# A change to a kernel

A Trainium2 kernel in Tile for eight cores. Each change is traced through the code before it is run; then its result is given, and at the end why.

## The inputs

From the reference program:

~~~python
D_MODEL = 1024
BATCH = 1
SEQ = 512
DEPTH = 2
GRID_W = 64
CTX_LEN = 256
N_MIXERS = 2
N_HEADS = 8
KV_HEADS = 2
GROUP = N_HEADS // KV_HEADS
HEAD_DIM = D_MODEL // N_HEADS
Q_DIM = N_HEADS * HEAD_DIM
KV_DIM = KV_HEADS * HEAD_DIM
AXIS_DIM = HEAD_DIM // 2
AXIS_PAIRS = AXIS_DIM // 2
ROPE_THETA = 10000.0
Q_BLOCK = 128
ATTN_SCALE = 1.0 / math.sqrt(HEAD_DIM)
POOL_WINDOWS = (2, 4, 8, 16)
POOL_GROUPS = len(POOL_WINDOWS)
POOL_CH = D_MODEL // POOL_GROUPS
D_FF = 2816
CONV_W = 3
N_MOD = 6
EPS = 1e-6
kernel_name = "hybrid_attn_pool_convffn_diffusion_trunk"
_drawn_inputs = setup_float32
def setup_float32(seed: int = 0) -> dict:
    key = jax.random.key(0)
    ks = jax.random.split(key, 32)
    f32 = jnp.float32
    n_attn = (DEPTH + N_MIXERS - 1) // N_MIXERS
    n_pool = DEPTH // N_MIXERS
    nrm = lambda k, shape, s: jax.random.normal(k, shape, f32) * s
    gain = lambda k, shape: 1.0 + 0.05 * jax.random.normal(k, shape, f32)
    return {
        "x": nrm(ks[0], (BATCH, SEQ, D_MODEL), 1.0),
        "c": nrm(ks[1], (BATCH, D_MODEL), 1.0),
        "ctx": nrm(ks[2], (BATCH, CTX_LEN, D_MODEL), 1.0),
        "c_ctx": nrm(ks[3], (D_MODEL,), 1.0),
        "w_mod": nrm(ks[4], (DEPTH, D_MODEL, N_MOD * D_MODEL), 0.5 * D_MODEL ** -0.5),
        "b_mod": nrm(ks[5], (DEPTH, N_MOD * D_MODEL), 0.02),
        "g_pre_mix": gain(ks[6], (DEPTH, D_MODEL)),
        "g_post_mix": gain(ks[7], (DEPTH, D_MODEL)),
        "g_pre_ffn": gain(ks[8], (DEPTH, D_MODEL)),
        "g_post_ffn": gain(ks[9], (DEPTH, D_MODEL)),
        "w_qkv": nrm(ks[10], (n_attn, D_MODEL, Q_DIM + 2 * KV_DIM), D_MODEL ** -0.5),
        "g_q": gain(ks[11], (n_attn, HEAD_DIM)),
        "g_k": gain(ks[12], (n_attn, HEAD_DIM)),
        "w_o": nrm(ks[13], (n_attn, Q_DIM, D_MODEL), Q_DIM ** -0.5),
        "w_pool": nrm(ks[14], (n_pool, POOL_GROUPS, POOL_CH, POOL_CH), POOL_CH ** -0.5),
        "b_pool": nrm(ks[15], (n_pool, POOL_GROUPS, POOL_CH), 0.02),
        "pool_scale": gain(ks[16], (n_pool, D_MODEL)),
        "w_up": nrm(ks[17], (DEPTH, D_MODEL, 2 * D_FF), D_MODEL ** -0.5),
        "conv_w": nrm(ks[18], (DEPTH, CONV_W, D_FF), CONV_W ** -0.5),
        "conv_b": nrm(ks[19], (DEPTH, D_FF), 0.02),
        "w_down": nrm(ks[20], (DEPTH, D_FF, D_MODEL), D_FF ** -0.5),
    }
def setup_float32(seed=0):
    import zlib
    import numpy as np
    out = dict(_drawn_inputs(seed))
    spreads = {}
    factors = {'g_pre_mix': 3.556,
     'g_post_mix': 2.795,
     'g_post_ffn': 2.804,
     'g_q': 8.0,
     'g_k': 8.0,
     'b_pool': 8.0,
     'pool_scale': 4.211,
     'conv_b': 8.0}
    for name, (base, spread) in spreads.items():
        noise = np.random.default_rng([zlib.crc32(name.encode()), seed]).standard_normal(out[name].shape)
        drawn = base * np.exp(spread * noise) if base else spread * noise
        out[name] = __import__('jax').numpy.asarray(drawn.astype(out[name].dtype))
    for name, factor in factors.items():
        out[name] = (out[name] * factor).astype(out[name].dtype)
    return out
def setup_inputs():
    return {k: jnp.asarray(v).astype(jnp.bfloat16) for k, v in setup_float32(0).items()}
~~~

## The kernel

This version passes the check below.

~~~python
import math
import ml_dtypes
import numpy as np
import concourse.bass as bass
from concourse import mybir
A = mybir.ActivationFunctionType
O = mybir.AluOpType
X = mybir.AxisListType
BF = mybir.dt.bfloat16
F16 = mybir.dt.float16
F32 = mybir.dt.float32
ALL = ("core_a", "core_b", "hbm")
RG = [list(range(8))]
EPS = 1e-6
SCALE = 1.0 / math.sqrt(128.0)
INFLIGHT = 4
WARM_A, WARM_B, WARM_C = 6, 5, 3
FFM = [(0, 128), (128, 128), (256, 96)]
def input_shard_spec():
    return {
        "x": (None, ALL, None),
        "ctx": (None, ALL, None),
        "c": (None, ALL),
        "c_ctx": (ALL,),
        "w_mod": (None, ALL, None),
        "conv_w": (None, None, ALL),
        "conv_b": (None, ALL),
    }
def _tables():
    inv = 10000.0 ** (-np.arange(32, dtype=np.float64) / 32)
    t = np.arange(512)
    ang = np.stack([(t // 64)[:, None] * inv, (t % 64)[:, None] * inv], axis=1)
    cos, sin = np.cos(ang), np.sin(ang)
    C = np.stack([cos, cos], axis=2).reshape(512, 128)
    S = np.stack([-sin, sin], axis=2).reshape(512, 128)
    rope = np.zeros((8, 128, 2, 96), np.float32)
    rope[:, :, 0, 64:] = 1.0
    for r in range(8):
        rope[r, :, 0, :64] = C[r * 64:(r + 1) * 64].T
        rope[r, :, 1, :64] = S[r * 64:(r + 1) * 64].T
    own = np.zeros((8, 128, 2, 4, 64), np.float32)
    halo = np.zeros((8, 128, 4, 64), np.float32)
    for r in range(8):
        for g, w in enumerate((2, 4, 8, 16)):
            for u in range(64):
                tt = r * 64 + u
                lo, hi = max(0, tt - w // 2), min(512, tt + w - w // 2)
                for s in range(lo, hi):
                    v = 1.0 / (hi - lo) - (1.0 if s == tt else 0.0)
                    rs, us = s // 64, s % 64
                    if rs == r:
                        own[r, us, 0, g, u] = v
                        own[r, 64 + us, 1, g, u] = v
                    elif us < 8:
                        halo[r, rs * 8 + us, g, u] = v
                    else:
                        halo[r, 64 + rs * 8 + us - 56, g, u] = v
    band = np.concatenate([own.reshape(8, 128, 512), halo.reshape(8, 128, 256)], axis=2)
    return rope, band.astype(np.float16)
def _consts16():
    ident = np.eye(128)
    perm = np.zeros((128, 128))
    for d in range(128):
        perm[d ^ 32, d] = 1.0
    p = np.arange(128)
    comb = (p[:, None] % 64 == p[None, :] % 64) / 1024.0
    combc = (p[:, None] % 32 == p[None, :] % 32) / 1024.0
    return np.concatenate([ident, perm, comb, combc], axis=1).astype(np.float16)
def kernel(tc, ins, outs):
    nc = tc.nc
    out = outs[0]
    V, S, G, T, SP = nc.vector, nc.scalar, nc.gpsimd, nc.tensor, nc.sync
    rope_np, band_np = _tables()
    rope_d = nc.inline_tensor(rope_np, name="rope_tab")
    band_d = nc.inline_tensor(band_np, name="band_tab")
    c16_d = nc.inline_tensor(_consts16(), name="c16_tab")
    pid = SP.partition_id()
    SYNC = mybir.DependencyInfo(mybir.DependencyClass.Sync, mybir.DependencyReason.DATA)
    with (
        tc.sbuf_pool(name="sb", bufs=1) as sb,
        tc.sbuf_pool(name="wk", bufs=1) as wk,
        tc.psum_pool(name="pp", bufs=1) as pp,
        tc.manual_schedule(),
    ):
        def bank(name):
            return pp.tile([128, 512], F32, name=name, tag="b", bufs=8)
        recent = []
        gates = []
        def gate(i):
            gates.append(i)
        def wload(dst, src):
            i = SP.dma_start(out=dst, in_=src)
            if len(recent) >= INFLIGHT:
                tc.add_manual_dep(i.ins, recent[-INFLIGHT].ins.name, SYNC, reason="bounded prefetch")
            while gates:
                tc.add_manual_dep(i.ins, gates.pop().ins.name, SYNC, reason="after the exchange")
            recent.append(i)
        cc = sb.tile([128, 2], BF, name="cc")
        S.dma_start(out=cc[:, 0:1], in_=ins["c"].rearrange("o p -> p o"))
        S.preload_act_table_set("natural_log_exp_and_others")
        eps = sb.tile([128, 1], F32, name="eps")
        V.memset(eps[:], EPS)
        zero = sb.tile([128, 1], F32, name="zero")
        V.memset(zero[:], 0.0)
        onesb = sb.tile([128, 128], BF, name="onesb")
        V.memset(onesb[:], 1.0)
        mean = sb.tile([128, 128], BF, name="mean")
        V.memset(mean[:], 1.0 / 128)
        warm = sb.tile([128, 512], BF, name="warm")
        V.memset(warm[:], 0.0)
        def warmup(n, b=None):
            b = bank("pw") if b is None else b
            for _ in range(n):
                T.matmul(b[:], warm[:, 0:128], warm[:], start=True, stop=True)
        xf = sb.tile([128, 512], BF, name="xf")
        cf = sb.tile([64, 512], BF, name="cf")
        wm0 = sb.tile([128, 6144], BF, name="wm0", tag="wm")
        c16 = sb.tile([128, 4, 128], F16, name="c16")
        SP.dma_start(out=cc[:, 1:2], in_=ins["c_ctx"][:].unsqueeze(1))
        wload(wm0[:, 0:1024], ins["w_mod"][0, :, 0:1024])
        wload(wm0[:, 1024:2048], ins["w_mod"][0, :, 1024:2048])
        S.dma_start(out=xf[0:64, :], in_=ins["x"][0, :, 0:512])
        SP.dma_start(out=xf[64:128, :], in_=ins["x"][0, :, 512:1024])
        S.dma_start(out=c16[:], in_=c16_d[:, :].rearrange("p (k f) -> p k f", k=4))
        SP.dma_start(out=cf[0:32, :], in_=ins["ctx"][0, :, 0:512])
        S.dma_start(out=cf[32:64, :], in_=ins["ctx"][0, :, 512:1024])
        pa = sb.tile([114, 128], BF, name="pa")
        pb = sb.tile([56, 128], BF, name="pb")
        cv = sb.tile([8, 352], BF, name="cv")
        brow = sb.tile([1, 1024], BF, name="brow")
        G.dma_start(out=pa[0:96, :], in_=ins["b_mod"].rearrange("l (k p) -> (l k) p", p=128))
        G.dma_start(out=pa[96:112, :], in_=ins["g_pre_mix"].rearrange("l (k p) -> (l k) p", p=128))
        G.dma_start(out=pa[112:113, :], in_=ins["g_q"][:, :])
        G.dma_start(out=pa[113:114, :], in_=ins["g_k"][:, :])
        wkv = sb.tile([128, 8, 512], BF, name="wkv", tag="wkv")
        wq = [sb.tile([128, 8, 512], BF, name=f"wq{hq}", tag=f"wdn10{hq}") for hq in range(2)]
        wq_r = ins["w_qkv"][0].rearrange("(j p) n -> p j n", p=128)
        def load_qkv():
            for q in range(1, 4):
                wload(wkv[:, 2 * q:2 * q + 2, :], wq_r[:, 2 * q:2 * q + 2, 1024:1536])
            SP.dma_start(out=rope[:], in_=rope_d[bass.ds(pid, 1)].rearrange("o p c t -> (o p) c t"))
            for hq in range(2):
                for q in range(4):
                    wload(wq[hq][:, 2 * q:2 * q + 2, :], wq_r[:, 2 * q:2 * q + 2, hq * 512:(hq + 1) * 512])
        def load_mod0():
            for q in range(4):
                wload(wm0[:, 2048 + q * 1024:3072 + q * 1024], ins["w_mod"][0, :, 2048 + q * 1024:3072 + q * 1024])
        wload(wkv[:, 0:2, :], wq_r[:, 0:2, 1024:1536])
        rope = sb.tile([128, 2, 96], F32, name="rope")
        band = sb.tile([128, 768], F16, name="band")
        wo = sb.tile([128, 8, 1024], BF, name="wo", tag="bigB")
        wup = [None] * 2
        wdn = [[None] * 3 for l in range(2)]
        wm1 = sb.tile([128, 6144], BF, name="wm1", tag="wm")
        wpl = sb.tile([128, 4, 2, 256], BF, name="wpl")
        def load_wo():
            wo_r = ins["w_o"][0].rearrange("(j p) n -> p j n", p=128)
            for q in range(8):
                wload(wo[:, q, :], wo_r[:, q, :])
        def load_pool():
            for g in range(0, 4, 2):
                wload(wpl[:, g:g + 2], ins["w_pool"][0, g:g + 2].rearrange("g (k p) e -> p g k e", p=128))
            SP.dma_start(out=band[:], in_=band_d[bass.ds(pid, 1)].rearrange("o p f -> (o p) f"))
        def load_mod1(qs):
            for q in qs:
                wload(wm1[:, q * 1024:(q + 1) * 1024], ins["w_mod"][1, :, q * 1024:(q + 1) * 1024])
        def load_up(l, qs=range(2)):
            wup[l] = wup[l] or sb.tile([128, 8, 2, 352], BF, name=f"wup{l}", tag="wup")
            r = ins["w_up"][l].rearrange("(j p) n -> p j n", p=128)
            for q in qs:
                for hv in range(2):
                    wload(wup[l][:, 4 * q:4 * q + 4, hv, :], r[:, 4 * q:4 * q + 4, bass.ds(pid * 352 + hv * 2816, 352)])
        def load_dn(l, m, qs=range(8)):
            r = ins["w_down"][l].rearrange("(r k) n -> k r n", k=352)
            o, n = FFM[m]
            tag = f"wdn{l}{m}" if l == 0 else ("bigA", "bigB", "wdn00")[m]
            if wdn[l][m]:
                t = None
            elif tag == "bigA":
                t = [sb.tile([128, 4, 1024], BF, name=f"wdn{l}{m}{i}", tag=f"wdn10{i}") for i in range(2)]
            else:
                w = sb.tile([128, 8, 1024], BF, name=f"wdn{l}{m}", tag=tag)
                t = [w[:, 0:4, :], w[:, 4:8, :]]
            wdn[l][m] = wdn[l][m] or t
            t = wdn[l][m]
            for q in qs:
                wload(t[q // 4][0:n, q % 4, :], r[o:o + n, q, :])
        ident, perm = c16[:, 0, :], c16[:, 1, :]
        cmb = sb.tile([128, 2, 128], F32, name="cmb")
        comb, combc = cmb[:, 0, :], cmb[:, 1, :]
        def rstd(dst, ms, bias=eps):
            n = dst.shape[0]
            S.activation(dst, ms, A.Ln, bias=bias[0:n, :])
            S.activation(dst, dst, A.Exp, scale=-0.5, bias=zero[0:n, :])
        def rstd_sqrt(dst, ms, bias=eps):
            S.activation(dst, ms, A.Sqrt, bias=bias[0:dst.shape[0], :])
            V.reciprocal(dst, dst)
        nothing = lambda *a: None
        def gather(dst, src, pattern):
            with tc.collective(replica_groups=RG, shared_outs=[dst], sems=1) as col:
                (recv,) = col.sems
                inc = col.remote_dma_broadcast_einops(dst, src, remote_sem=recv, repeat=pattern)
                col.wait_inc(recv, inc, acquire=[dst])
        pw = bank("pw")
        warmup(8, pw)
        sc = sb.tile([128, 2], F16, name="sc")
        e1 = sb.tile([128, 2], F32, name="e1")
        S.activation(e1[:], cc[:], A.Exp, scale=-1.0)
        V.tensor_scalar(e1[:], e1[:], 1.0, None, O.add)
        V.reciprocal(e1[:], e1[:])
        V.tensor_tensor(sc[:], e1[:], cc[:], O.mult)
        pm = bank("pm")
        for kj in range(16):
            T.matmul(pm[:, kj * 2:kj * 2 + 2], wm0[:, kj * 128:(kj + 1) * 128], sc[:], start=True, stop=True)
        mp = sb.tile([128, 32], F32, name="mp")
        gate(V.tensor_copy(mp[:], pm[:, 0:32]))
        load_qkv()
        ma = sb.tile([128, 8, 32], F32, name="ma")
        gather(ma[:], mp[:], "R p f -> S p R f")
        for i, n in enumerate(("g_post_mix", "g_pre_ffn", "g_post_ffn")):
            G.dma_start(out=pb[i * 16:(i + 1) * 16, :], in_=ins[n].rearrange("l (k p) -> (l k) p", p=128))
        G.dma_start(out=pb[48:56, :], in_=ins["pool_scale"].rearrange("l (k p) -> (l k) p", p=128))
        G.dma_start(out=cv[0:6, :], in_=ins["conv_w"].rearrange("l j f -> (l j) f"))
        G.dma_start(out=cv[6:8, :], in_=ins["conv_b"][:, :])
        G.dma_start(out=brow[:], in_=ins["b_pool"].rearrange("l g e -> l (g e)"))
        junkA = wk.tile([128, 512], BF, name="junkA")
        junkV = wk.tile([128, 512], BF, name="junkV")
        V.tensor_copy(cmb[:], c16[:, 2:4, :])
        r0 = sb.tile([128, 1], F32, name="r0")
        rc = sb.tile([64, 1], F32, name="rc")
        s2 = sb.tile([128, 1], F32, name="s2")
        sy = sb.tile([128, 1], F32, name="sy")
        ssc = sb.tile([64, 1], F32, name="ssc")
        ptp = bank("ptp")
        T.matmul(ptp[:, 0:114], pa[:], ident[0:114, 0:114], start=True, stop=True)
        S.activation(junkA[:], xf[:], A.Square, accum_out=sy[:])
        S.activation(junkA[0:64, :], cf[:], A.Square, accum_out=ssc[:])
        pst, pstc = bank("pst"), bank("pstc")
        T.matmul(pst[:, 0:1], comb, sy[:], start=True, stop=True)
        T.matmul(pstc[0:64, 0:1], combc[0:64, 0:64], ssc[:], start=True, stop=True)
        pcol = sb.tile([128, 114], F32, name="pcol")
        V.tensor_copy(pcol[:], ptp[:, 0:114])
        rstd(r0[:], pst[:, 0:1])
        bmod = pcol[:, 0:96].rearrange("p (l k j) -> p l k j", l=2, k=6)
        gpre = pcol[:, 96:112].rearrange("p (l j) -> p l j", l=2)
        m1 = sb.tile([128, 2, 8, 2], F32, name="m1")
        V.tensor_reduce(m1[:].rearrange("p k j v -> p (k j v)"), ma[:].rearrange("p r f -> p f r"), X.X, O.add)
        V.tensor_tensor(m1[:], m1[:], bmod[:, 0, 0:2, :].unsqueeze(3).to_broadcast([128, 2, 8, 2]), O.add)
        Gm = sb.tile([128, 2, 8], F32, name="Gm")
        V.scalar_tensor_tensor(Gm[:].rearrange("p v j -> p j v"), m1[:, 1, :, :], 1.0,
                               gpre[:, 0, :].unsqueeze(2).to_broadcast([128, 8, 2]), O.add, O.mult)
        def diag_of(r, n, name):
            d = wk.tile([128, 128], F16, name=name, tag=name)
            V.tensor_scalar(d[0:n, 0:n], ident[0:n, 0:n], r, None, O.mult)
            return d
        def transposed(b, src, n, d):
            for i in range(4):
                T.matmul(b[:, i * n:(i + 1) * n], src[0:n, i * 128:(i + 1) * 128], d[0:n, 0:n], start=True, stop=True)
        dx = diag_of(r0[:], 128, "dx")
        rstd(rc[:], pstc[0:64, 0:1])
        dc = diag_of(rc[:], 64, "dc")
        bx, bc = bank("bx"), bank("bc")
        transposed(bx, xf, 128, dx)
        transposed(bc, cf, 64, dc)
        warmup(WARM_A, pw)
        hT = sb.tile([128, 8, 96], F16, name="hT")
        t1 = wk.tile([128, 512], F32, name="t1", tag="t1")
        t2 = wk.tile([128, 512], F32, name="t2", tag="t2")
        for v, b, nt, o, t in ((0, bx, 64, 0, t1), (1, bc, 32, 64, t2)):
            n = 4 * nt * 2
            tv = t[:, 0:n].rearrange("p (h i t) -> p h i t", h=2, i=4)
            gb = Gm[:, v, :].rearrange("p (h i) -> p h i", h=2).unsqueeze(3).to_broadcast([128, 2, 4, nt])
            V.tensor_tensor(tv, b[:, 0:n].rearrange("p (i h t) -> p h i t", i=4, h=2), gb, O.mult)
            V.tensor_tensor(hT[:, :, o:o + nt], t[:, 0:n].rearrange("p (j t) -> p j t", j=8),
                            m1[:, 0, :, v].unsqueeze(2).to_broadcast([128, 8, nt]), O.add)
        nsx0 = sb.tile([128, 1], F32, name="nsx0")
        V.tensor_scalar(nsx0[:], pst[:, 0:1], -1.0, None, O.mult)
        bex0 = sb.tile([128, 1], F32, name="bex0")
        V.tensor_scalar(bex0[:], pst[:, 0:1], EPS, None, O.add)
        gq, gk = pcol[:, 112:113], pcol[:, 113:114]
        kown = sb.tile([128, 2, 96], F16, name="kown")
        vown = sb.tile([96, 256], BF, name="vown")
        kall = sb.tile([128, 8, 2, 96], F16, name="kall")
        vall = sb.tile([96, 8, 256], BF, name="vall")
        pk, pv_ = bank("pk"), bank("pv")
        for g in range(2):
            for j in range(8):
                T.matmul(pk[:, g * 96:(g + 1) * 96], wkv[:, j, g * 128:(g + 1) * 128], hT[:, j, :],
                         start=(j == 0), stop=(j == 7))
        rawk = wk.tile([128, 192], F16, name="rawk")
        V.tensor_scalar(rawk[:], pk[:, 0:192], gk, None, O.mult)
        sqk = wk.tile([128, 192], BF, name="sqk")
        S.activation(sqk[:], pk[:, 0:192], A.Square)
        psq = [bank("psq0"), bank("psq1")]
        def q_mm(heads):
            for h in heads:
                for j in range(8):
                    T.matmul(psq[h // 4][:, h % 4 * 64:h % 4 * 64 + 64], wq[h // 4][:, j, h % 4 * 128:h % 4 * 128 + 128],
                             hT[:, j, 0:64], start=(j == 0), stop=(j == 7))
        pkp, pko = bank("pkp"), bank("pko")
        for j in range(8):
            T.matmul(pv_[0:96, 0:256], hT[:, j, :], wkv[:, j, 256:512], start=(j == 0), stop=(j == 7))
        T.matmul(pkp[:, 0:192], perm, rawk[:], start=True, stop=True)
        T.matmul(pko[:, 0:192], mean[:], sqk[:], start=True, stop=True)
        q_mm(range(4))
        rsk = wk.tile([128, 192], F32, name="rsk")
        rstd(rsk[:], pko[:, 0:192])
        def rope_mul(t, src, which, nh, tt):
            V.tensor_tensor(t[:, 0:nh * tt].rearrange("p (h t) -> p h t", h=nh), src.rearrange("p (h t) -> p h t", h=nh),
                            rope[:, which, 0:tt].unsqueeze(1).to_broadcast([128, nh, tt]), O.mult)
        rope_mul(t1, rawk[:], 0, 2, 96)
        rope_mul(t2, pkp[:, 0:192], 1, 2, 96)
        V.tensor_tensor(t1[:, 0:192], t1[:, 0:192], t2[:, 0:192], O.add)
        S.copy(vown[:], pv_[0:96, 0:256])
        gqs = sb.tile([128, 1], F32, name="gqs")
        gate(V.tensor_tensor(kown[:].rearrange("p g t -> p (g t)"), t1[:, 0:192], rsk[:], O.mult))
        with tc.collective(replica_groups=RG, shared_outs=[kall[:], vall[:]], sems=2) as col:
            ks, vs = col.sems
            inc = col.remote_dma_broadcast_einops(kall[:], kown[:], remote_sem=ks, repeat="R p g t -> S p R g t")
            col.wait_inc(ks, inc, acquire=[kall[:]])
            inc = col.remote_dma_broadcast_einops(vall[:], vown[:], remote_sem=vs, repeat="R p f -> S p R f")
            col.wait_inc(vs, inc, acquire=[vall[:]])
        load_mod0()
        load_wo()
        load_up(0)
        load_dn(0, 0, range(6))
        V.tensor_scalar(gqs[:], gq, SCALE, None, O.mult)
        q16 = [sb.tile([128, 4, 64], F16, name=f"q16{i}") for i in range(2)]
        rq = [sb.tile([128, 2], F32, name=f"rq{i}") for i in range(2)]
        nrq = [sb.tile([128, 2], F32, name=f"nrq{i}") for i in range(2)]
        raws, pqps, sqqs = {}, {}, {}
        def q_perm(i):
            rawq = raws[i] = wk.tile([128, 256], F16, name="rawq", tag="rawq", bufs=2)
            V.tensor_scalar(rawq[:], psq[i][:, 0:256], gqs[:], None, O.mult)
            pqps[i] = bank("pqp")
            T.matmul(pqps[i][:, 0:256], perm, rawq[:], start=True, stop=True)
        def q_sq(i):
            sqq = sqqs[i] = wk.tile([128, 256], BF, name="sqq", tag="sqq", bufs=2)
            S.activation(sqq[:], psq[i][:, 0:256], A.Square)
        def q_rms(i):
            pqs = bank("pqs")
            for qt in range(2):
                T.matmul(pqs[:, qt:qt + 1], sqqs[i][:, qt * 128:(qt + 1) * 128], mean[:, 0:1], start=True, stop=True)
            rstd(rq[i][:], pqs[:, 0:2])
        def q_rope(i):
            rope_mul(t1, raws[i][:], 0, 4, 64)
            rope_mul(t2, pqps[i][:, 0:256], 1, 4, 64)
            V.tensor_tensor(q16[i][:].rearrange("p h t -> p (h t)"), t1[:, 0:256], t2[:, 0:256], O.add)
        def q_neg(i):
            V.tensor_scalar(nrq[i][:], rq[i][:], -1.0, None, O.mult)
        q_perm(0)
        q_sq(0)
        q_rms(0)
        q_rope(0)
        q_neg(0)
        pt2 = bank("pt2")
        T.matmul(pt2[:, 0:56], pb[:], ident[0:56, 0:56], start=True, stop=True)
        for m, (o, n) in enumerate(FFM):
            T.matmul(pt2[0:n, 64 + m * 8:72 + m * 8], cv[:, o:o + n], ident[0:8, 0:8], start=True, stop=True)
        pco2 = sb.tile([128, 56], F32, name="pco2")
        S.copy(pco2[:], pt2[:, 0:56])
        cvc = sb.tile([128, 3, 8], F32, name="cvc")
        S.copy(cvc[:, 0:2, :], pt2[:, 64:80].rearrange("p (m k) -> p m k", m=2))
        S.copy(cvc[0:96, 2, :], pt2[0:96, 80:88])
        gvec = pco2[:, 0:48].rearrange("p (n l j) -> p n l j", n=3, l=2)
        pscol = pco2[:, 48:56]
        ma2 = sb.tile([128, 8, 32], F32, name="ma2")
        pm2 = []
        def mod0_mm():
            pm2.append(bank("pm2"))
            for kj in range(32):
                T.matmul(pm2[0][:, kj:kj + 1], wm0[:, 2048 + kj * 128:2048 + (kj + 1) * 128], sc[:, 0:1], start=True, stop=True)
        def mod0_exchange():
            mp2 = sb.tile([128, 32], F32, name="mp2")
            S.copy(mp2[:], pm2[0][:, 0:32])
            gather(ma2[:], mp2[:], "R p f -> S p R f")
        def diag8(eng, col_ap, name):
            dd = wk.tile([128, 8, 128], F16, name="dd" + name, tag="ddp" if eng is G else "dd")
            eng.tensor_tensor(dd[:], ident.unsqueeze(1).to_broadcast([128, 8, 128]),
                              col_ap.unsqueeze(2).to_broadcast([128, 8, 128]), O.mult)
            return dd
        ddps = diag8(G, pscol, "ps")
        nbs, sms, Ps, sbk, dps, pTs, oTs = {}, {}, {}, {}, {}, {}, {}
        def scores(qt):
            sbk[qt] = (bank("sa"), bank("sb"))
            for hh in range(2):
                T.matmul(sbk[qt][hh][:, 0:384], q16[qt // 2][:, qt % 2 * 2:qt % 2 * 2 + 2, :], kall[:, 4 * hh:4 * hh + 4, qt // 2, :],
                         start=True, stop=True)
        def rowmax(qt, other=None, before_nb=None):
            steps = inv_sum(other) if other is not None else iter(())
            m = wk.tile([128, 2], F32, name="mx", tag="mx", bufs=4)
            for hh in range(2):
                V.tensor_reduce(m[:, hh:hh + 1], sbk[qt][hh][:, 0:384], X.X, O.max)
                next(steps, None)
            if before_nb:
                before_nb()
            n = wk.tile([128, 1], F32, name="nb", tag="nb", bufs=4)
            V.scalar_tensor_tensor(n[:], m[:, 0:1], m[:, 1:2], nrq[qt // 2][:, qt % 2:qt % 2 + 1], O.max, O.mult)
            nbs[qt] = n
            next(steps, None)
        def expo(qt):
            s = wk.tile([128, 2], F32, name="sm", tag="sm", bufs=4)
            p = wk.tile([128, 768], F16, name="P", tag="P", bufs=3)
            for hh in range(2):
                S.activation(p[:, hh * 384:(hh + 1) * 384], sbk[qt][hh][:, 0:384], A.Exp, scale=rq[qt // 2][:, qt % 2:qt % 2 + 1],
                             bias=nbs[qt][:], accum_out=s[:, hh:hh + 1])
            Ps[qt], sms[qt] = p, s
        def inv_sum(qt):
            s = sms[qt]
            ss = wk.tile([128, 1], F32, name="ss", tag="ss", bufs=2)
            V.tensor_tensor(ss[:], s[:, 0:1], s[:, 1:2], O.add)
            yield
            V.reciprocal(ss[:], ss[:])
            yield
            dps[qt] = wk.tile([128, 128], F16, name="dp", tag="dp", bufs=3)
            V.tensor_scalar(dps[qt][:], ident, ss[:], None, O.mult)
            yield
        pTb, pos = {}, {}
        def transp_mm(qt, nwarm=0):
            pTb[qt] = (bank("pt0"), bank("pt1"))
            if nwarm:
                warmup(nwarm, pTb[qt][0])
            for r in range(8):
                T.matmul(pTb[qt][r // 4][0:96, r % 4 * 128:(r % 4 + 1) * 128], Ps[qt][:, r * 96:(r + 1) * 96], dps[qt][:],
                         start=True, stop=True)
            pTs[qt] = [wk.tile([96, 4, 128], F16, name="pT", tag=f"pT{hh}", bufs=2) for hh in range(2)]
        def transp_ev(qt, hh):
            src = pTb[qt][hh][0:96, :].rearrange("p (r t) -> p r t", r=4)
            S.copy(pTs[qt][hh][:], src) if hh == 0 else V.tensor_copy(pTs[qt][hh][:], src)
        def pv_mm(qt):
            g = qt // 2
            po = bank("po")
            for r in range(8):
                T.matmul(po[:, 0:128], vall[:, r, g * 128:(g + 1) * 128], pTs[qt][r // 4][:, r % 4, :],
                         start=(r == 0), stop=(r == 7))
            pos[qt] = po
        def oT_of(qt):
            oTs[qt] = wk.tile([128, 2, 64], F16, name="oT", tag="oT", bufs=2)
            return oTs[qt][:].rearrange("p h t -> p (h t)")
        def o_ev(qt):
            S.copy(oT_of(qt), pos[qt][:, 0:128])
        def wo_part(qt):
            for cb in range(2):
                for hh in range(2):
                    for hf in range(2):
                        c0 = hf * 512 + cb * 256
                        T.matmul(psy[cb][hf * 64:(hf + 1) * 64, 0:256], oTs[qt][:, hh, :], wo[:, 2 * qt + hh, c0:c0 + 256],
                                 start=(qt == 0 and hh == 0), stop=(qt == 3 and hh == 1), tile_position=(0, 64 * hf))
        scores(0)
        q_mm(range(4, 8))
        scores(1)
        rowmax(0)
        expo(0)
        q_perm(1)
        q_sq(1)
        rowmax(1)
        expo(1)
        q_rope(1)
        warmup(3)
        q_rms(1)
        warmup(3)
        scores(2)
        scores(3)
        mod0_mm()
        rowmax(2, 0, lambda: q_neg(1))
        transp_mm(0, 3)
        expo(2)
        mod0_exchange()
        rowmax(3, 1)
        transp_ev(0, 0)
        transp_ev(0, 1)
        transp_mm(1, 2)
        expo(3)
        pv_mm(0)
        transp_ev(1, 0)
        for _ in inv_sum(2):
            pass
        transp_ev(1, 1)
        transp_mm(2, 1)
        o_ev(0)
        for _ in inv_sum(3):
            pass
        transp_ev(2, 0)
        transp_ev(2, 1)
        pv_mm(1)
        transp_mm(3)
        psy = [bank("psyA"), bank("psyB")]
        wo_part(0)
        transp_ev(3, 0)
        transp_ev(3, 1)
        m2 = sb.tile([128, 4, 8], F32, name="m2")
        V.tensor_reduce(m2[:].rearrange("p k j -> p (k j)"), ma2[:].rearrange("p r f -> p f r"), X.X, O.add)
        V.tensor_tensor(m2[:], m2[:], bmod[:, 0, 2:6, :], O.add)
        gg = sb.tile([128, 4, 8], F32, name="gg")
        V.tensor_tensor(gg[:, 0, :], m2[:, 0, :], gvec[:, 0, 0, :], O.mult)
        ddm0 = diag8(V, gg[:, 0, :], "m0")
        o_ev(1)
        pv_mm(2)
        wo_part(1)
        o_ev(2)
        pv_mm(3)
        o_ev(3)
        wo_part(2)
        def row_mm(dd, name):
            b = bank("row" + name)
            for h in range(2):
                T.matmul(b[h * 64:(h + 1) * 64, :], onesb[:, 0:64], dd[:, 4 * h:4 * h + 4, :], start=True, stop=True,
                         tile_position=(0, 64 * h))
            return b
        def row_of(dd, name, eng=None):
            b = row_mm(dd, name)
            r = sb.tile([128, 512], F32, name="row" + name, tag="row" + name[0], bufs=1)
            V.tensor_copy(r[:], b[:]) if eng is V else S.copy(r[:], b[:])
            return r
        rowm0 = row_of(ddm0, "m0", V)
        wo_part(3)
        V.tensor_tensor(gg[:, 1, :], m2[:, 3, :], gvec[:, 2, 0, :], O.mult)
        Gf0 = sb.tile([128, 8], F32, name="Gf0")
        V.scalar_tensor_tensor(Gf0[:], m2[:, 2, :], 1.0, gvec[:, 1, 0, :], O.add, O.mult)
        COLS = (slice(0, 256), slice(256, 512))
        def post(ps, ggrow, x, nsx, bex, apart, fill, mid=None, lnexp=False):
            t = wk.tile([128, 512], BF, name="tp", tag="t2")
            syy, sxt, stt = (wk.tile([128, 2], F32, name=n, tag=n, bufs=2) for n in ("syy", "sxt", "stt"))
            def dots(c, k):
                V.scalar_tensor_tensor(junkV[:, c], t[:, c], 2.0, x[:, c], O.mult, O.mult, accum_out=sxt[:, k:k + 1])
                S.activation(junkA[:, c], t[:, c], A.Square, accum_out=stt[:, k:k + 1])
            for cb, c in enumerate(COLS):
                S.activation(junkA[:, c], ps[cb][:, 0:256], A.Square, accum_out=syy[:, cb:cb + 1])
                V.tensor_tensor(t[:, c], ps[cb][:, 0:256], ggrow[:, c], O.mult)
                if apart:
                    dots(c, cb)
            if not apart:
                dots(slice(0, 512), 0)
            st, st2, st3 = bank("st"), bank("st2"), bank("st3")
            def sums(k):
                T.matmul(st[:, 0:1], comb, syy[:, k:k + 1], start=(k == 0), stop=(k == 1))
            def sums2(k, last):
                T.matmul(st2[:, 0:1], comb, sxt[:, k:k + 1], start=(k == 0), stop=last)
                T.matmul(st3[:, 0:1], comb, stt[:, k:k + 1], start=(k == 0), stop=last)
            fill = fill or [nothing] * 4
            sums(0)
            fill[0](None if apart else ps[0])
            if apart:
                sums2(0, False)
            fill[1](ps[0])
            sums(1)
            fill[2](ps[0])
            sums2(1 if apart else 0, True)
            fill[3](ps[0])
            ry = wk.tile([128, 1], F32, name="ry", tag="ry", bufs=2)
            inv = rstd if lnexp else rstd_sqrt
            inv(ry[:], st[:, 0:1], eps)
            if mid:
                mid(t, ry)
            u = wk.tile([128, 1], F32, name="u", tag="u", bufs=2)
            V.tensor_scalar(u[:], st3[:, 0:1], ry[:], st2[:, 0:1], O.mult, O.add)
            V.scalar_tensor_tensor(u[:], u[:], ry[:], nsx[:], O.mult, O.max)
            rn = wk.tile([128, 1], F32, name="rn", tag="rn", bufs=2)
            inv(rn[:], u[:], bex)
            def advance():
                n = sb.tile([128, 1], F32, name="nsx", tag="nsx", bufs=2)
                V.tensor_tensor(n[:], nsx[:], u[:], O.subtract)
                b = sb.tile([128, 1], F32, name="bex", tag="bex", bufs=2)
                V.tensor_tensor(b[:], bex[:], u[:], O.add)
                return n, b
            return t, ry, rn, advance
        def resid(t, ry, xres, name):
            xn = sb.tile([128, 512], F32, name="xr" + name, tag="xr", bufs=2)
            V.scalar_tensor_tensor(xn[:], t[:], ry[:], xres[:], O.mult, O.add)
            return xn
        psrow = sb.tile([128, 1024], F16, name="psrow")
        psr = []
        def fill_psr(b):
            for h in range(2):
                psr.append(bank("psr"))
                T.matmul(psr[h][:], onesb[:], ddps[:, 4 * h:4 * h + 4, :], start=True, stop=True)
            warmup(2, b)
        def dummy(n):
            return lambda b: warmup(n, b)
        ta = post(psy, rowm0, xf, nsx0, bex0, False, (nothing, dummy(1), fill_psr, dummy(3)), lnexp=True)
        def ffn(l, tup, xres, xbf, gcol, shcol, after_h, fill, after_a):
            t, ryp, rn, advance = tup
            d = wk.tile([128, 128], F16, name="dx", tag="dx")
            S.activation(d[:], ident, A.Copy, scale=rn[:])
            d2 = wk.tile([128, 128], F16, name="d2", tag="dc")
            V.tensor_scalar(d2[:], ident, rn[:], ryp[:], O.mult, O.mult)
            bt = [bank("bf0"), bank("bf1"), bank("bf2")]
            js = [[0], [4], [1, 5], [2, 3, 6, 7]]
            def tr(i, second):
                k = min(i, 2)
                o = (i - k) * 128
                T.matmul(bt[k][:, o:o + 128], (t if second else xbf)[:, i * 128:(i + 1) * 128], (d2 if second else d)[:],
                         start=second, stop=not second)
            for i in range(4):
                tr(i, True)
                tr(i, False)
            hp = [sb.tile([128, len(j), 64], BF, name=f"h{l}{k}", tag=f"h{k}") for k, j in enumerate(js)]
            hall = [sb.tile([128, 8, len(j), 64], BF, name=f"hall{l}{k}", tag=f"hall{k}") for k, j in enumerate(js)]
            with tc.collective(replica_groups=RG, shared_outs=[x[:] for x in hall], sems=4) as col:
                for k, jj in enumerate(js):
                    for n, j in enumerate(jj):
                        hf, i = j // 4, j % 4
                        o = max(i - 2, 0) * 128 + hf * 64
                        src = bt[min(i, 2)][:, o:o + 64]
                        if k < 3:
                            V.tensor_scalar(hp[k][:, n, :], src, gcol[:, j:j + 1], shcol[:, j:j + 1], O.mult, O.add)
                        else:
                            last = S.activation(hp[k][:, n, :], src, A.Identity, scale=gcol[:, j:j + 1], bias=shcol[:, j:j + 1])
                for k in range(4):
                    inc = col.remote_dma_broadcast_einops(hall[k][:], hp[k][:], remote_sem=col.sems[k],
                                                          repeat="R p a t -> S p R a t")
                    col.wait_inc(col.sems[k], inc, acquire=[hall[k][:]])
            gate(last)
            after_h()
            xin = resid(t, ryp, xres, f"f{l}")
            sums = advance()
            pg = [None] * 3
            pv = [None] * 3
            def up(ps, m, gv, k):
                o, n = FFM[m]
                for n_, j in enumerate(js[k]):
                    T.matmul(ps[0:n, :], wup[l][:, j, gv, o:o + n], hall[k][:, :, n_, :],
                             start=(k == 0), stop=(k == 3 and n_ == 3))
            warmup(WARM_B)
            for m in range(3):
                pg[m] = bank(f"pg{m}")
            for k in range(3):
                for m in range(3):
                    up(pg[m], m, 0, k)
            fill[0]()
            gs = []
            for m, (o, n) in enumerate(FFM):
                w = lambda k: cvc[0:n, m, l * 3 + k:l * 3 + k + 1]
                up(pg[m], m, 0, 3)
                g = wk.tile([128, 512], F32, name="gs", tag="gs", bufs=3)
                S.activation(g[0:n, :], pg[m][0:n, :], A.Identity, scale=w(1), bias=cvc[0:n, m, 6 + l:7 + l])
                V.scalar_tensor_tensor(g[0:n, 1:512], pg[m][0:n, 0:511], w(0), g[0:n, 1:512], O.mult, O.add)
                V.scalar_tensor_tensor(g[0:n, 0:511], pg[m][0:n, 1:512], w(2), g[0:n, 0:511], O.mult, O.add)
                gs.append(g)
            for m, (o, n) in enumerate(FFM):
                S.activation(gs[m][0:n, :], gs[m][0:n, :], A.Silu)
            S.preload_act_table_set("sqrt_and_others")
            fill[2]()
            aall = [sb.tile([128, 8, 64], BF, name=f"aall{l}{m}", tag=f"aall{m}") for m in range(3)]
            with tc.collective(replica_groups=RG, shared_outs=[x[:] for x in aall], sems=3) as col:
                for m, (o, n) in enumerate(FFM):
                    pv[m] = bank(f"pv{m}")
                    for k in range(4):
                        up(pv[m], m, 1, k)
                    a = sb.tile([128, 8, 64], BF, name=f"a{l}{m}", tag=f"a{m}")
                    last = V.tensor_tensor(a[0:n].rearrange("p s t -> p (s t)"), gs[m][0:n, :], pv[m][0:n, :], O.mult)
                    inc = col.remote_dma_broadcast_einops(aall[m][0:n], a[0:n], remote_sem=col.sems[m],
                                                          rearrange="R p S t -> S p R t")
                    col.wait_inc(col.sems[m], inc, acquire=[aall[m][0:n]])
            gate(last)
            after_a()
            fill[3]()
            py = [bank("pyA"), bank("pyB")]
            for m, (o, n) in enumerate(FFM):
                if m == 2:
                    fill[4](xin)
                order = [(r, cb) for r in range(8) for cb in range(2)] if m < 2 else [(r, cb) for cb in range(2) for r in range(8)]
                for r, cb in order:
                    for hf in range(2):
                        c0 = hf * 512 + cb * 256
                        T.matmul(py[cb][hf * 64:(hf + 1) * 64, 0:256], aall[m][0:n, r, :],
                                 wdn[l][m][r // 4][0:n, r % 4, c0:c0 + 256],
                                 start=(m == 0 and r == 0), stop=(m == 2 and r == 7), tile_position=(0, 64 * hf))
            return py, xin, sums
        m3 = sb.tile([128, 6, 8], F32, name="m3")
        Gm1 = sb.tile([128, 8], F32, name="Gm1")
        Gf1 = sb.tile([128, 8], F32, name="Gf1")
        ma3 = sb.tile([128, 8, 16], F32, name="ma3")
        ma4 = sb.tile([128, 8, 24], F32, name="ma4")
        wps = sb.tile([128, 4, 2, 256], F16, name="wps", tag="wkv")
        brp = sb.tile([1, 1024], F16, name="brp")
        rows, dds = {}, {}
        def after_h0():
            load_dn(0, 0, range(6, 8))
            load_dn(0, 1)
            load_dn(0, 2)
            load_mod1((1, 2))
            load_pool()
            load_mod1((3, 4, 5))
            dds["f0"] = diag8(V, gg[:, 1, :], "f0")
            S.preload_act_table_set("silu_and_others")
            for h in range(2):
                S.copy(psrow[:, h * 512:(h + 1) * 512], psr[h][:])
        def fill00():
            rows["f0"] = row_of(dds["f0"], "f0")
            V.tensor_tensor(brp[:], brow[:], psrow[0:1, :], O.mult)
        mp3 = [sb.tile([128, 8 * n], F32, name=f"mp3{n}") for n in (2, 3)]
        def mod1(k0, n):
            b = bank("pm3")
            for kj in range(8 * n):
                c0 = (k0 * 8 + kj) * 128
                T.matmul(b[:, kj:kj + 1], wm1[:, c0:c0 + 128], sc[:, 0:1], start=True, stop=True)
            return S.copy(mp3[n - 2][:], b[:, 0:8 * n])
        def after_a0():
            pass
        x1b = wk.tile([128, 512], BF, name="x1b", tag="xb", bufs=2)
        def keep_x1(xin):
            S.copy(x1b[:], xin[:])
        py0, x1, sums0 = ffn(0, ta, xf, xf, Gf0[:], m2[:, 1, :], after_h0, (fill00, nothing, nothing, nothing, keep_x1), after_a0)
        xw = wk.tile([128, 512], BF, name="xw", tag="xb", bufs=2)
        def mid0(t, ry):
            V.scalar_tensor_tensor(xw[:], t[:], ry[:], x1b[:], O.mult, O.add)
        tb = post(py0, rows["f0"], x1b, *sums0, True, (dummy(1), lambda b: mod1(1, 2), dummy(1), dummy(6)), mid0)
        xn = sb.tile([128, 512], BF, name="xn")
        V.tensor_scalar(xn[:], xw[:], tb[2][:], None, O.mult)
        halo = sb.tile([128, 2, 512], BF, name="halo")
        with tc.collective(replica_groups=RG, shared_outs=[ma3[:], halo[:]], sems=2) as col:
            mrecv, recv = col.sems
            inc3 = col.remote_dma_broadcast_einops(ma3[:], mp3[0][:], remote_sem=mrecv, repeat="R p f -> S p R f")
            inc = 0
            for e in range(2):
                for h in range(2):
                    p0 = h * 64 + e * 56
                    inc += col.remote_dma_broadcast_einops(halo[e * 64:(e + 1) * 64, h, :], xn[p0:p0 + 8, :],
                                                           remote_sem=recv, repeat="R p f -> S (R p) f")
            col.wait_inc(mrecv, inc3, acquire=[ma3[:]])
            col.wait_inc(recv, inc, acquire=[halo[:]])
        bown = band[:, 0:512].rearrange("p (h g t) -> p h g t", h=2, g=4)
        bhal = band[:, 512:768].rearrange("p (g t) -> p g t", g=4)
        pt = bank("pt")
        def pool_mm(own):
            for j in range(8):
                h, i, g = j // 4, j % 4, j // 2
                T.matmul(pt[:, j * 64:(j + 1) * 64], xn[:, i * 128:(i + 1) * 128] if own else halo[:, h, i * 128:(i + 1) * 128],
                         bown[:, h, g, :] if own else bhal[:, g, :], start=own and j == 0, stop=not own and j == 7)
        pool_mm(True)
        gate(mod1(3, 3))
        gather(ma4[:], mp3[1][:], "R p f -> S p R f")
        load_up(1)
        load_dn(1, 0, range(4))
        warmup(2)
        pv = psrow[:].rearrange("p (g e) -> p g e", g=4)
        def scale_pool(g):
            V.tensor_tensor(wps[:, g], wpl[:, g], pv[:, g].unsqueeze(1).to_broadcast([128, 2, 256]), O.mult)
        scale_pool(0)
        scale_pool(2)
        def mods(k0, n, ma):
            V.tensor_reduce(m3[:, k0:k0 + n, :].rearrange("p k j -> p (k j)"), ma[:].rearrange("p r f -> p f r"), X.X, O.add)
            V.tensor_tensor(m3[:, k0:k0 + n, :], m3[:, k0:k0 + n, :], bmod[:, 1, k0:k0 + n, :], O.add)
        mods(1, 2, ma3)
        V.tensor_tensor(gg[:, 2, :], m3[:, 2, :], gvec[:, 0, 1, :], O.mult)
        V.scalar_tensor_tensor(Gm1[:], m3[:, 1, :], 1.0, gpre[:, 1, :], O.add, O.mult)
        dds["m1"] = dd = wk.tile([128, 8, 128], F16, name="ddm1", tag="dd")
        for j in range(8):
            S.activation(dd[:, j, :], ident, A.Copy, scale=gg[:, 2, j:j + 1])
        scale_pool(1)
        scale_pool(3)
        pool_mm(False)
        warmup(3)
        pld = [sb.tile([128, 2, 2, 64], BF, name=f"pld{g2}") for g2 in range(2)]
        for g2 in range(2):
            V.tensor_tensor(pld[g2][:], pt[:].rearrange("p (h g k t) -> p g h k t", h=2, g=2, k=2)[:, g2],
                            Gm1[:].rearrange("p (h g k) -> p g h k", h=2, g=2)[:, g2].unsqueeze(3).to_broadcast([128, 2, 2, 64]), O.mult)
        x2 = resid(tb[0], tb[1], x1, "b")
        sums1 = tb[3]()
        pyp = [bank("pypA"), bank("pypB")]
        for g2 in range(2):
            for k in range(3):
                for h in range(2):
                    g = 2 * h + g2
                    o = pyp[g2][h * 64:(h + 1) * 64, 0:256]
                    if k == 0:
                        T.matmul(o, onesb[0:1, 0:64], brp[:, g * 256:(g + 1) * 256], start=True, stop=False,
                                 tile_position=(0, 64 * h))
                    else:
                        T.matmul(o, pld[g2][:, h, k - 1, :], wps[:, g, k - 1, :], start=False, stop=(k == 2),
                                 tile_position=(0, 64 * h))
            if g2 == 0:
                rows["m1"] = row_of(dds["m1"], "m1")
        def mid1(t, ry):
            mods(3, 3, ma4)
            V.tensor_tensor(gg[:, 3, :], m3[:, 5, :], gvec[:, 2, 1, :], O.mult)
            V.scalar_tensor_tensor(Gf1[:], m3[:, 4, :], 1.0, gvec[:, 1, 1, :], O.add, O.mult)
        tcx = post(pyp, rows["m1"], xw, *sums1, False, (dummy(1), dummy(1), dummy(3), dummy(3)), mid1)
        def fill11():
            rows["f1"] = row_of(dds["f1"], "f1")
        def after_h1():
            load_dn(1, 0, range(4, 8))
            load_dn(1, 1)
            load_dn(1, 2)
            S.preload_act_table_set("silu_and_others")
            dds["f1"] = diag8(V, gg[:, 3, :], "f1")
        py1, x3, _ = ffn(1, tcx, x2, xw, Gf1[:], m3[:, 3, :], after_h1, (fill11, nothing, nothing, nothing, nothing), nothing)
        t = wk.tile([128, 512], F32, name="tl", tag="t2")
        syl = wk.tile([128, 2], F32, name="syl", tag="syy", bufs=2)
        for cb, c in enumerate(COLS):
            S.activation(junkA[:, c], py1[cb][:, 0:256], A.Square, accum_out=syl[:, cb:cb + 1])
            V.tensor_tensor(t[:, c], py1[cb][:, 0:256], rows["f1"][:, c], O.mult)
        ps = bank("st")
        for k in range(2):
            T.matmul(ps[:, 0:1], comb, syl[:, k:k + 1], start=(k == 0), stop=(k == 1))
        ry = wk.tile([128, 1], F32, name="ryl", tag="ry", bufs=2)
        rstd_sqrt(ry[:], ps[:, 0:1])
        xo = [sb.tile([128, 256], BF, name=f"xo{pc}") for pc in range(2)]
        xall = [sb.tile([128, 8, 256], BF, name=f"xall{pc}", tag=("hall3", "wkv")[pc]) for pc in range(2)]
        with tc.collective(replica_groups=RG, shared_outs=[x[:] for x in xall], sems=2) as col:
            for pc in range(2):
                c = slice(pc * 256, (pc + 1) * 256)
                V.scalar_tensor_tensor(xo[pc][:], t[:, c], ry[:], x3[:, c], O.mult, O.add)
                inc = col.remote_dma_broadcast_einops(xall[pc][:], xo[pc][:], remote_sem=col.sems[pc], repeat="R p f -> S p R f")
                col.wait_inc(col.sems[pc], inc, acquire=[xall[pc][:]])
        for pc in range(2):
            for h in range(2):
                (SP if h == 0 else S).dma_start(
                    out=out[0, :, h * 512 + pc * 256:h * 512 + pc * 256 + 256].rearrange("(r t) f -> t r f", r=8),
                    in_=xall[pc][h * 64:(h + 1) * 64, :, :])
~~~

## The check

Each version is built for the chip and then run in the instruction-level simulator with its race detector on. The run must end, and the outputs must be finite and agree with the reference within bounds. A version can fail by a data race, a semaphore race, a deadlock, NaN or inf, wrong values, a read of memory that it has not written, or a refusal by the build. The simulator fills memory that was never written with NaN and refuses most reads of bytes that still belong to an earlier tile. Tile gives a tile its slot at its first write; tiles of one tag take their slots in the order in which the code first writes them, while other ready work may be reordered; a deadlock over slots is found when the kernel is built. The race detector takes semaphore waits and drains, with what follows from them, as order. Queue order serves between TensorE's matmuls and transposes, except in the row-tile case below; on another engine it does not order a compute instruction's write after an earlier compute instruction's read, whatever the distance. It also counts as data races, when nothing orders them, two engines on one PSUM bank and 32-partition quadrant, reads included; two matmuls from different row tiles of one tiling mode into one bank and quadrant; and two Pool instructions in which different Q7 cores both read or both write the same 16 partitions, the cores being counted from each operand's start partition. A wait on an engine's compute instruction covers its earlier compute instructions. Most reads of SBUF or PSUM bytes last written under another tensor's name are refused, padding included.

## Change 1, to the kernel above

~~~diff
--- before.py
+++ after.py
@@ -3,6 +3,7 @@
 import numpy as np
 import concourse.bass as bass
 from concourse import mybir
+from concourse.libnrt import get_dma_mask_from_physical, logical_to_physical_core_id
 A = mybir.ActivationFunctionType
 O = mybir.AluOpType
 X = mybir.AxisListType
@@ -798,12 +799,23 @@
         rstd_sqrt(ry[:], ps[:, 0:1])
         xo = [sb.tile([128, 256], BF, name=f"xo{pc}") for pc in range(2)]
         xall = [sb.tile([128, 8, 256], BF, name=f"xall{pc}", tag=("hall3", "wkv")[pc]) for pc in range(2)]
+        for pc in range(2):
+            c = slice(pc * 256, (pc + 1) * 256)
+            V.scalar_tensor_tensor(xo[pc][:], t[:, c], ry[:], x3[:, c], O.mult, O.add)
         with tc.collective(replica_groups=RG, shared_outs=[x[:] for x in xall], sems=2) as col:
-            for pc in range(2):
-                c = slice(pc * 256, (pc + 1) * 256)
-                V.scalar_tensor_tensor(xo[pc][:], t[:, c], ry[:], x3[:, c], O.mult, O.add)
-                inc = col.remote_dma_broadcast_einops(xall[pc][:], xo[pc][:], remote_sem=col.sems[pc], repeat="R p f -> S p R f")
-                col.wait_inc(col.sems[pc], inc, acquire=[xall[pc][:]])
+            for arm in tc.SwitchCoreId([mybir.EngineType.Pool], n=128):
+                rank = arm.logical % 8
+                base = arm.logical - rank
+                node = arm.pa.phys - logical_to_physical_core_id(arm.logical, 0)
+                root = logical_to_physical_core_id(base, 0) + node
+                for pc in range(2):
+                    col.remote_dma(xall[pc][:, rank, :], xo[pc][:], remote_sem=col.sems[pc], pid=root % 8,
+                                   routing_id=arm.pa.rid, dma_engine_mask=get_dma_mask_from_physical(arm.pa.phys, root))
+                if rank == 0:
+                    peers = [logical_to_physical_core_id(base + r, 0) + node for r in range(8)]
+                    inc = sum(get_dma_mask_from_physical(p, root).bit_count() for p in peers)
+                    for pc in range(2):
+                        col.wait_inc(col.sems[pc], inc, acquire=[xall[pc][:]])
         for pc in range(2):
             for h in range(2):
                 (SP if h == 0 else S).dma_start(
~~~

### Trace

1. The diff, hunk by hunk.
 - Import hunk: adds `get_dma_mask_from_physical` and `logical_to_physical_core_id`. It touches no buffer.
 - Final hunk, first part: the two `V.scalar_tensor_tensor(xo[pc][:], ...)` move out of the collective into a loop ahead of it, with the same operands `t`, `ry`, `x3`.
 - Final hunk, second part: `remote_dma_broadcast_einops(xall[pc][:], xo[pc][:], ...)` and its `wait_inc` go. In their place stands `tc.SwitchCoreId([Pool], n=128)` with one `remote_dma` per `pc` and arm, into `xall[pc][:, rank, :]` at `pid=root % 8`. The `wait_inc` stands under `if rank == 0:`.
 - Unchanged after it: four `dma_start` into `out` with `in_=xall[pc][h * 64:(h + 1) * 64, :, :]`. No `if` guards them.

2. The moved arithmetic. `xo[0]` and `xo[1]` are `[128, 256]` BF tiles with tags of their own. `t` is `[128, 512]` F32, and the slices are 0:256 and 256:512. `ry` is written by `rstd_sqrt` and `x3` by `resid` inside `ffn(1, ...)`, both earlier in the code. Is `xo` read before it is written? Each `remote_dma` names `xo[pc][:]` as source, and that access comes after the Vector write in the trace, so Tile draws the wait. The order holds for both trips.

3. Shapes of the new transfer. The destination `xall[pc][:, rank, :]` is 128 partitions by 256 BF, 512 bytes at byte offset rank * 512 of a 4096-byte row. The source is 128 by 256 BF. For rank 0 the bytes are 0:512, for rank 3 1536:2048, for rank 7 3584:4096. The eight slices are disjoint and fill the row, so two senders do not overlap on the receiver. The dtypes agree, and both ends are SBUF.

4. Who receives. For arm.logical = 0, rank = 0 and base = 0; the target is root, the core of logical 0. For arm.logical = 3, rank = 3 and base = 0, with the same root. For arm.logical = 7, again root. For arm.logical = 8, base = 8 and its group has its own root. So in a group of eight every core sends both pieces to one core, the one of rank 0. On that core each `xall[pc]` receives eight slices. On ranks 1 to 7 no line addresses `xall` as a destination.

5. The count on rank 0. `inc` sums `get_dma_mask_from_physical(p, root).bit_count()` over eight peers. Each sender's mask is computed from the same function with its own `arm.pa.phys` and root. The sum therefore counts the engines of all eight masks if each engine posts one. The Trainium skill's page on DMA says each participating engine's last descriptor is an ordered +1 on the semaphore. What `remote_dma` itself adds to a remote semaphore is not in the printed lines. Each `pc` has its own `col.sems[pc]`, so one piece's increments cannot fill the other's wait. On rank 0 nothing disagrees visibly.

6. Ranks 1 to 7: is there any wait or write on their `xall` before the output DMAs? The removed block gave every core a broadcast from all eight cores into its own `xall[pc]`, and a `col.wait_inc(..., acquire=[xall[pc][:]])`. The new wait stands under `if rank == 0:`, a Python test on the arm, so the arms of ranks 1 to 7 contain only two sends. After the switch the code is common to all cores again, and `in_=xall[pc][h * 64:(h + 1) * 64, :, :]` is issued on SP for h = 0 and on the ACT queue for h = 1 on every core.

7. What those bytes hold on, say, rank 3. `xall[0]` has tag `hall3`: its slot was used by `hall03` and then `hall13`, each `[128, 8, 4, 64]` BF = 4096 bytes, the same size as `xall[0]`. The last writes there are the layer-1 exchange, under the name `h all13`. `xall[1]` has tag `wkv`: the slot, sized by `wkv` at 8192 bytes, was last written by `scale_pool` as `wps`, `[128, 4, 2, 256]` F16 = 4096 bytes. Nothing on rank 3 writes either slot as `xall`.

8. A correction to step 7: the name of the first is `hall13`, from `name=f"hall{l}{k}"` with l = 1, k = 3. The finding stands. The first output DMA, pc = 0 and h = 0, reads partitions 0:64 of 4096 bytes last written under `hall13`. The check refuses most reads of bytes last written under another tensor's name. The DMAs of pc = 1 meet the bytes of `wps` in the same way.

9. Could the output of ranks 1 to 7 simply be ignored? Whether their `out` is compared is not printed. It does not matter for this access: the DMA's read of SBUF happens on the core itself, ahead of any comparison. If the read were let through, the stale values would reach `out` as finite numbers, which would be a second failure wherever that copy is compared.

10. Could it hang or race first? No wait exists on ranks 1 to 7 that lacks an increment, and rank 0's wait has eight senders. On rank 0, the remote writes and the output DMAs are separated by the `acquire` wait. On the other ranks nothing writes `xall`, so no write there races the reads; the earlier accessors of the slots lie behind Tile's slot release. How the builder takes a `SwitchCoreId` inside a collective is not shown.

11. Weighing. The certain fault is the unguarded read of `xall` on seven of eight cores, where the slots still hold `hall13` and `wps`; it is met on every schedule. The count of step 5 and the switch of step 10 are only open points. The forecast is a refused read of bytes belonging to an earlier tile.

Verdict before the run: it reads memory that it has not written, or goes out of bounds (chance of passing: 9 in 100).

### Result

The version read memory that it had not written, or went out of bounds.

~~~text
concourse.bass_interp.WorkerFailure: Worker process crashed during simulation: 3 (exit code 1), 4 (exit code 1), 5 (exit code 1), 6 (exit code 1), 7 (exit code 1)
Worker 3 raised RuntimeError: Attempt to read data for sbuf tensor xall0_1561 (id: 217) accessed memory that's potentially conflicting with
- hall13_1301 (line 599, id: 195)
(The other workers' errors are in this exception's `raised`, and on stderr.)
~~~

## Trying a fix

Steps 6 to 8 found it. Worker 3 reads `xall0_1561` over `hall13_1301`; the other workers' errors are not shown. Only rank 0 receives `xall`, so only rank 0 may issue the four output reads. A Pool switch after the collective supplies that guard.

~~~diff
--- before.py
+++ after.py
@@ -817,7 +817,9 @@
                     for pc in range(2):
                         col.wait_inc(col.sems[pc], inc, acquire=[xall[pc][:]])
-        for pc in range(2):
-            for h in range(2):
-                (SP if h == 0 else S).dma_start(
-                    out=out[0, :, h * 512 + pc * 256:h * 512 + pc * 256 + 256].rearrange("(r t) f -> t r f", r=8),
-                    in_=xall[pc][h * 64:(h + 1) * 64, :, :])
+        for arm in tc.SwitchCoreId([mybir.EngineType.Pool], n=128):
+            if arm.logical % 8 == 0:
+                for pc in range(2):
+                    for h in range(2):
+                        G.dma_start(
+                            out=out[0, :, h * 512 + pc * 256:h * 512 + pc * 256 + 256].rearrange("(r t) f -> t r f", r=8),
+                            in_=xall[pc][h * 64:(h + 1) * 64, :, :])
~~~

Ranks 1 to 7 no longer read `xall`, so the stale bytes of `hall13` and `wps` stay untouched. On rank 0 the reads come after the join and wait for the announced count. The main risk is that `out` of the other ranks is compared: it now stays unwritten there. The count that `remote_dma` delivers is a second risk, since the seven early crashes hid whether rank 0's wait can end. Chance of passing: 57 in 100.

The patched version passed the check.

The pass shows that limiting the reads to rank 0 ends the refusal, that the announced count holds in the simulator, and that the check does not need `out` written on ranks 1 to 7; the patched version was not run on a chip. The patch cures the fault and keeps the gather. It gives up issuing from SP and ACT: all four DMAs now go from Pool. The forecast's "seven early crashes" is false: the message names five workers.

## Why change 1 failed

The check refuses most reads of bytes last written under another tensor's name. Before the change, the broadcast filled `xall` on every core. `wait_inc` only declares a count, and after the arms join the reads wait for the largest count of any arm, to which the join pads the others; on seven cores that wait passes with nothing received.

The refusal is the simulator's. Let through, the reads would copy old bytes to `out` there.

The trace in hindsight. Step 6 decided it, with steps 7 and 8 naming the owner. Step 6 looks for a wait only in the arms and so takes ranks 1 to 7 to have none; after the join their reads do wait, for a count that the join pads, so the fault is the missing write and not a missing wait. Step 7's "h all13" is a slip that step 8 corrected. The doubts of steps 5 and 10, the mask count and the switch inside a collective, are settled for the simulator by the patched version, which keeps those lines. Step 9 left open which copy is compared; the patched version writes `out` only on rank 0 and passes, so the check does not need the other cores' writes.

To carry over. When an exchange that filled a buffer on every core becomes a gather to one core, check that each later read of that buffer runs only on the core that receives, or on a core where something else fills the bytes first.
